# A change to a kernel

A Trainium2 kernel in Tile. Each change is traced through the code before it is run; then its result is given, and at the end why.

## The inputs

From the reference program:

~~~python
D_MODEL = 1024
BATCH = 1
SEQ = 256
DEPTH = 1
N_MEM = 256
NORM_EPS = 1e-6
NEG_INF = -1e30
MIX_WIDTH = D_MODEL
MOBA_WIDTH = MIX_WIDTH // 2
RET_WIDTH = MIX_WIDTH - MOBA_WIDTH
MOBA_HEAD_DIM = 64
MOBA_HEADS = MOBA_WIDTH // MOBA_HEAD_DIM
MOBA_BLOCK = 256
MOBA_TOPK = 3
MOBA_Q_BLOCK = 32
ROPE_THETA = 500000.0
ROPE_DIM = MOBA_HEAD_DIM // 4
RET_HEADS = 4
RET_V_DIM = RET_WIDTH // RET_HEADS
RET_QK_DIM = RET_V_DIM // 2
RET_CHUNK = 128
RET_THETA = 10000.0
CROSS_HEADS = 4
CROSS_HEAD_DIM = D_MODEL // CROSS_HEADS
D_FF = -(-8 * D_MODEL // (3 * 256)) * 256
W_MQ = MOBA_WIDTH
W_MK = MOBA_WIDTH
W_MV = MOBA_WIDTH
W_RQ = RET_HEADS * RET_QK_DIM
W_RK = RET_HEADS * RET_QK_DIM
W_RV = RET_WIDTH
W_RG = RET_WIDTH
IN_PROJ_WIDTH = W_MQ + W_MK + W_MV + W_RQ + W_RK + W_RV + W_RG
kernel_name = "hymba_moba_retnet_sandwich_layer"
_drawn_inputs = setup_inputs
def setup_inputs(seed: int = 0) -> dict:
    key = jax.random.key(seed)
    ks = jax.random.split(key, 16)
    def w(k, shape, fan_in):
        return jax.random.normal(k, shape, jnp.float32) * (fan_in ** -0.5)
    def gain(k):
        return 1.0 + 0.05 * jax.random.normal(k, (DEPTH, D_MODEL), jnp.float32)
    return {
        "x": jax.random.normal(ks[0], (BATCH, SEQ, D_MODEL), jnp.float32),
        "mem": jax.random.normal(ks[1], (BATCH, N_MEM, D_MODEL), jnp.float32),
        "g_pre_mix": gain(ks[2]),
        "w_in": w(ks[3], (DEPTH, D_MODEL, IN_PROJ_WIDTH), D_MODEL),
        "w_out": w(ks[4], (DEPTH, MIX_WIDTH, D_MODEL), MIX_WIDTH),
        "g_post_mix": gain(ks[5]),
        "g_pre_cross": gain(ks[6]),
        "g_mem": gain(ks[7]),
        "w_cq": w(ks[8], (DEPTH, D_MODEL, D_MODEL), D_MODEL),
        "w_ckv": w(ks[9], (DEPTH, D_MODEL, 2 * D_MODEL), D_MODEL),
        "w_co": w(ks[10], (DEPTH, D_MODEL, D_MODEL), D_MODEL),
        "g_post_cross": gain(ks[11]),
        "g_pre_ffn": gain(ks[12]),
        "w_gate_up": w(ks[13], (DEPTH, D_MODEL, 2 * D_FF), D_MODEL),
        "w_down": w(ks[14], (DEPTH, D_FF, D_MODEL), D_FF),
        "g_post_ffn": gain(ks[15]),
    }
def setup_inputs(seed=0):
    import zlib
    import numpy as np
    out = dict(_drawn_inputs(seed))
    spreads = {}
    factors = {}
    for name, (base, spread) in spreads.items():
        noise = np.random.default_rng([zlib.crc32(name.encode()), seed]).standard_normal(out[name].shape)
        drawn = base * np.exp(spread * noise) if base else spread * noise
        out[name] = __import__('jax').numpy.asarray(drawn.astype(out[name].dtype))
    for name, factor in factors.items():
        out[name] = (out[name] * factor).astype(out[name].dtype)
    return out
~~~

## The kernel

This version passes the check below. Parts that the changes do not touch are left out, as marked.

~~~python
from contextlib import ExitStack
import concourse.bass as bass
import concourse.tile as tile
from concourse import mybir
from concourse._compat import with_exitstack
F32 = mybir.dt.float32
F32R = mybir.dt.float32r
BF16 = mybir.dt.bfloat16
AF = mybir.ActivationFunctionType
ALU = mybir.AluOpType
AX = mybir.AxisListType
P = 128
D = 1024
EPS = 1e-6
MOBA_HEADS = 8
RET_HEADS = 4
CROSS_HEADS = 4
RING = 9
RAW = 6
FFN_Q = 64
HOMES = {0: ('hA', 'kT', None, None), 1: ('hB', 'qv', None, None), 2: ('hA', 'kT', 'ret', '21'),
         3: ('hB', 'qv', None, None), 4: ('hA', 'kT', 'ret', '12')}
SEVEN = tuple(HOMES)
ON_CHIP = (4, 3, 2, 1)
DMA_LOW = ()
HOME_LOADS = "late-pool"
USE = '0:1 0:2 1:1 1:2 r20 r21 0:5 0:6 0:3 0:7 0:4 1:5 d20 1:6 1:3 d21 1:7 d0 1:4 d1 2:1 d2 2:2 2:5 d3 2:6 2:3 d4 2:7 2:4 d5 3:1 d6 3:2 d7 3:5 d8 3:6 3:3 d9 3:7 d10 3:4 d11 4:1 d12 4:5 d13 4:2 4:6 d14 4:3 4:7 d15 4:4'.split()
SPLIT = '0:1 0:2 1:1 1:2 r20 0:5 r21 0:3 0:6 0:7 0:4 1:5 d20 1:3 1:6 d21 1:7 d0 1:4 d1 2:1 2:2 d2 2:5 2:3 d3 2:6 d4 2:7 d5 2:4 3:1 d6 3:2 d7 3:5 d8 3:3 3:6 d9 3:7 d10 3:4 d11 4:1 d12 4:2 4:5 d13 4:3 4:6 d14 4:7 d15 4:4'.split()
DOWN_END = (16, 17, 18, 19)
FIRST_OUT = (0, 512, 768, 1024)
LAST_OUT = (0, 768, 1024)
ROW_TILES = tuple(int(what[1:]) for what in USE if what[0] == "r")
ROWS_AT = FFN_Q
SEVEN_AT = ROWS_AT + 2 * len(ROW_TILES)
DOWN_AT = SEVEN_AT + 8 * len(SEVEN)
WAIT = {
    "cpb0": 2, "cpb1": 1, "cpv0": 7, "cpv1": 1, "cu0": 3, "cu1": 4, "ex_c0": 2, "ex_c1": 1, "ex_m00": 0,
    "ex_m10": 0, "ex_m11": 5, "f0_0": 8, "f0_1": 5, "g_add": 1, "g_silu": 5, "gate0": 3, "gate1": 6,
    "gp1": 5, "gp2": 0, "k_add": 0, "k_hl": 3, "lag": 2, "ret": 20, "low": 6, "mq": 0, "mb": 0, "mrow": 4, "ms": 21, "mst": 5,
    "nm_c0": 6, "nm_c1": 7, "nm_m00": 5, "nm_m10": 5, "nm_m11": 5, "pace": 58, "pv1": 2, "q_hl": 1, "ro0": 7,
    "ro1": 8, "rope_k0": 4, "rope_k1": 10, "rope_q0": 5, "rope_q1": 8, "rope_r0": 4, "rope_r1": 9, "rs": 0,
    "sc_c0": 0, "sc_c1": 0, "u0": 4, "u1": 3, "u2": 2, "u_add": 4, "u_mul": 4, "u_hl": 4, "xa_cross0": 0, "xa_cross1": 1,
    "xa_mix0": 8, "xa_mix1": 4, "near": 18, "now": 5, "sum": 3, "ts": 0, "ts0": 1, "ts1": 0, "s_silu": 4, "s_t0": 4, "s_mul": 1, "s_t1": 1, "xd": 4, "xh_cross0": 1, "xh_cross1": 1, "xh_mix0": 2, "xh_mix1": 2, "xn0": 2, "xn1": 2, "hold0": 1, "hold": 2, "hold_low": 3,
    "xs": 11, "fg0": 4, "fg1": 0, "xw_cross0": 4, "xw_cross1": 3, "xw_mix0": 4, "xw_mix1": 0,
}
WARM = 9
EARLY = 4
C_ID, C_MASK, C_MCOS, C_MSIN, C_RCOS, C_RSIN, C_DEC, C_END = 0, 128, 384, 416, 448, 576, 704, 1728
@with_exitstack
def tile_hybrid_layer(
    ctx: ExitStack,
    tc: tile.TileContext,
    gx: bass.AP,
# ... lines 54 to 60 left out
):
    nc = tc.nc
    ctx.enter_context(tc.manual_schedule())
    cpool = ctx.enter_context(tc.tile_pool(name="cpool", bufs=1))
    hlp = ctx.enter_context(tc.tile_pool(name="hlp", bufs=RING))
    rawp = ctx.enter_context(tc.tile_pool(name="rawp", bufs=RAW))
    stp = ctx.enter_context(tc.tile_pool(name="stp", bufs=1))
    t2k = ctx.enter_context(tc.tile_pool(name="t2k", bufs=7))
    p4 = ctx.enter_context(tc.tile_pool(name="p4", bufs=2))
    pt4 = ctx.enter_context(tc.tile_pool(name="pt4", bufs=3))
    actp = ctx.enter_context(tc.tile_pool(name="actp", bufs=1))
    sm = ctx.enter_context(tc.tile_pool(name="sm", bufs=12))
    psS = ctx.enter_context(tc.tile_pool(name="psS", bufs=1, space=bass.MemoryType.PSUM))
    psB = ctx.enter_context(tc.tile_pool(name="psB", bufs=3, space=bass.MemoryType.PSUM))
    psC = ctx.enter_context(tc.tile_pool(name="psC", bufs=1, space=bass.MemoryType.PSUM))
    def tok(t):
        return slice(t * P, (t + 1) * P)
    def tmp2k(name):
        return t2k.tile([P, 512], F32, tag="t2k", name=name)
    def small(name):
        return sm.tile([P, 8], F32, tag="sm", name=name)
    turn = [0]
    def accS(name, slot=None):
        if slot is None:
            slot = turn[0]
            turn[0] = (slot + 1) % 4
        return psS.tile([P, 512], F32, tag=f"S{slot}", name=name)
    def accB(name):
        return psB.tile([P, 512], F32, tag="B", name=name)
    def accC(name):
        return psC.tile([P, 4, P], F32, tag="C", name=name)
    cst = cpool.tile([P, C_DEC], F32, tag="cst", name="cst")
    gains = cpool.tile([P, 32], F32, tag="gains", name="gains")
    xg = t2k.tile([P, 512], F32, tag="t2k", name="xg")
    gp = gains.rearrange("p (g k) -> p g k", g=4)
    x_sb = cpool.tile([P, 2, D], F32, tag="x", name="x_sb")
    junk = cpool.tile([P, D], BF16, tag="junk", name="junk")
    mhalf = cpool.tile([P, 8], F32, tag="mhalf", name="mhalf")
# ... lines 99 to 103 left out
    T = {}
    rstd = {}
    emitted = set()
    def need(*keys):
        missing = [k for k in keys if k not in emitted]
        assert not missing, missing
    def st_tile(name, tag):
        T[f"{name}_k"] = stp.tile([P, 8, 512], F32R, tag=tag, name=name)
        T[name] = T[f"{name}_k"].rearrange("p k (s m) -> p s k m", s=2)
    raws, hls = {}, {}
    items = [("w", q) for q in range(FFN_Q)]
    queue = []
    sums = {}
    def load_home(engine, g, home, part, w):
        if part == 0:
            sums[(g, home)] = actp.tile([P, 2, D], F32, tag=home, name=f"sum_{home}{g}")
        engine.dma_start(sums[(g, home)][:, part, :], weights[w])
    def load_weight():
        if not queue:
            return
        q = queue.pop(0)
        kind, w = items[q][:2]
        if kind == "w":
            raws[q] = rawp.tile([P, D], F32, tag="raw", name=f"raw{q}")
            nc.sync.dma_start(raws[q], weights[w])
        else:
            for key in firsts[q]:
                if key[:2] not in follows:
                    load_home(nc.sync, *key)
            load_weight()
    homes = {}
    ringed = []
    split_at = {}
    keep = {}
    beside = {}
    firsts, follows, released = {}, {}, {}
    def free_home(q, i):
        if len(ringed) < RING or last_use[ringed[-RING]] + WAIT["lag"] <= i:
            return "hl"
        if q >= FFN_Q and ("oT", 7, 1) in emitted:
            for tag in ("qv", "kT", "ret", "hA", "hB"):
                if not keep[tag][0] - WAIT["ret"] < q <= keep[tag][1] and (tag not in homes or
                                                                           last_use[homes[tag]] + WAIT["lag"] <= i):
                    return tag
        return None
    def split_weight(q, parts=1, home="hl"):
        kind = items[q][0]
        dma_low = kind == "w" and items[q][1] - DOWN_AT in DMA_LOW
        if kind == "w":
            raw = raws.pop(q)
        else:
            g, tag, part = items[q][2:5]
            raw = sums[(g, tag)][:, part, :]
        if home == "hl":
            ringed.append(q)
            h = hlp.tile([P, 2, D], F32R, tag="hl", name=f"hl{q}")
        else:
            homes[home] = q
            h = actp.tile([P, 2, D], F32R, tag=home, name=f"hl{q}")
        w = D // parts
        for i in range(parts):
            n = slice(i * w, (i + 1) * w)
            nc.scalar.activation(h[:, 0, n], raw[:, n], AF.Copy)
            if dma_low:
                nc.scalar.activation(h[:, 1, n], h[:, 0, n].bitcast(F32), AF.Copy, scale=-1.0)
                nc.gpsimd.dma_start(h[:, 1, n], weights[items[q][1]], accum_op=ALU.add)
            else:
                nc.vector.tensor_tensor(out=h[:, 1, n], in0=raw[:, n], in1=h[:, 0, n].bitcast(F32), op=ALU.subtract)
        hls[q] = h
        split_at[q] = step_no[0]
        if kind != "w":
            plus, more = items[q][5:7]
            if plus is not None:
                nc.vector.tensor_tensor(out=raw, in0=raw, in1=sums[(g, plus)][:, part, :], op=ALU.add)
            if more is not None:
                nc.gpsimd.dma_start(raw, weights[more], accum_op=ALU.add)
            for key in released.get(q, ()):
                load_home(nc.gpsimd if HOME_LOADS == "late-pool" else nc.sync, *key)
        if kind == "w":
            load_weight()
    def inv_rms(key, ss0, ss1=None, n=1):
        v = small(f"v_{key}")
        if ss1 is None:
            nc.vector.tensor_scalar(v[:, :n], ss0, EPS, None, op0=ALU.add)
        else:
            nc.vector.tensor_scalar(v[:, :n], ss0, ss1, EPS, op0=ALU.add, op1=ALU.add)
        r = cpool.tile([P, 8], F32, tag=f"r_{key}", name=f"r_{key}")
        nc.gpsimd.tensor_tensor(out=r[:, :n], in0=v[:, :n], in1=mhalf[:, :n], op=ALU.pow)
        rstd[key] = r
        return r
    def mean_square(dst, src, n):
        nc.scalar.activation(junk[:, :n], src, AF.Square, scale=1.0 / 32.0, accum_out=dst)
    def gain_split(name, g, src, k):
        dst, cols = T[name], slice(0, 256)
        gain = (xg if name == "xT" else gains)[:, 8 * g + k:8 * g + k + 1]
        emitted.update(((name, k, 0), (name, k, 1)))
        nc.scalar.activation(dst[:, 0, k, cols], src, AF.Copy, scale=gain)
        nc.vector.scalar_tensor_tensor(dst[:, 1, k, cols], src, gain, dst[:, 0, k, cols].bitcast(F32), op0=ALU.mult,
                                       op1=ALU.subtract)
    def split4(name, k0, t, c, n=4):
        dst = T[name][:, 0] if name == "fT" else T[name]
        nc.scalar.activation(dst[:, 0, k0:k0 + n, tok(t)], c[:, :n, :], AF.Copy)
        nc.vector.tensor_tensor(out=dst[:, 1, k0:k0 + n, tok(t)], in0=c[:, :n, :],
                                in1=dst[:, 0, k0:k0 + n, tok(t)].bitcast(F32), op=ALU.subtract)
        emitted.update((name, k, t) for k in range(k0, k0 + n))
    def evac(dst, acc, r):
        nc.scalar.activation(dst, acc, AF.Copy, scale=r)
    def row_rms(key):
        T[f"R_{key}"] = cpool.tile([P, 256], F32, tag="R", name=f"R_{key}")
        c = accC(f"c_R_{key}")
        for t in range(2):
            nc.tensor.transpose(c[:, t, :], rstd[f"{key}{t}"][:, 0:1].to_broadcast([P, P]), ident)
        nc.scalar.activation(T[f"R_{key}"], c[:, 0:2, :].rearrange("p t k -> p (t k)"), AF.Copy)
    active = []
    step_no = [0]
    resumed = [0]
    def spawn(gen, wait=0):
        active.append([step_no[0] + wait, gen])
    def run_side():
        for item in list(active):
            while item[0] <= step_no[0]:
                resumed[0] += 1
                try:
                    item[0] = step_no[0] + next(item[1])
                except StopIteration:
                    active.remove(item)
                    break
    def moba_qk(kind, t, acc):
        nat = tmp2k(f"nat_{kind}{t}")
        evac(nat, acc, rstd[f"x{t}"][:, 0:1])
# ... lines 234 to 250 left out
    def softmax_unit(key, n, keys, scale, fill, row=None, finish=None, after=None):
# ... lines 252 to 258 left out
        p = p4.tile([P, D], F32, tag="p4", name=f"p_{key}")
# ... lines 260 to 279 left out
        if finish is None:
            pt = pt4.tile([P, 8, P], F32, tag="pt4", name=f"ptT_{key}")
# ... lines 282 to 293 left out
    def masked_banks(t, g):
        keys = P * (t + 1)
        mask = cst[:, C_MASK + 256 - keys:C_MASK + 256]
        T[f"s_m{t}{g}"] = [accS(f"s_m{t}{g}{e}", e) for e in range(2)]
        wide = mask[:, None, :].to_broadcast([P, 512 // keys, keys])
        one, two = [s.rearrange("p (h k) -> p h k", k=keys) for s in T[f"s_m{t}{g}"]]
        nc.scalar.activation(one, wide, AF.Copy)
        nc.vector.tensor_copy(two, wide)
        yield 0
    def moba_unit(t, g, after=None):
# ... lines 304 to 320 left out
    def moba_units():
        yield from moba_unit(0, 0, masked_banks(1, 0))
        yield WAIT["u1"]
        yield from moba_unit(1, 0, masked_banks(1, 1))
        yield WAIT["u2"]
        yield from moba_unit(1, 1)
# ... lines 327 to 399 left out
        on = tmp2k(f"on{t}")
# ... lines 401 to 405 left out
    def ret_gate(t, acc):
        sg = tmp2k(f"rsg{t}")
        nc.scalar.activation(sg, acc, AF.Silu, scale=rstd[f"x{t}"][:, 0:1])
        on = T[f"ron{t}"]
        nc.vector.tensor_tensor(out=on, in0=on, in1=sg, op=ALU.mult)
        yield WAIT[f"gate{t}"]
        c = accC(f"c_ro{t}")
        for j in range(4):
            nc.tensor.transpose(c[:, j, :], on[:, j * P:(j + 1) * P], ident)
        split4("mixT", 4, t, c)
    posts = {}
    def load_gpost(i, wait=0):
        if wait:
            yield wait
        g = cpool.tile([P, D], F32, tag="gpost", name=f"gpost{i}")
        nc.sync.dma_start(g, gpost[i:i + 1, :].to_broadcast([P, D]))
        T["gpost"] = g
        yield 0
    def post_half(stage, t, half, acc):
        key = f"{stage}{t}"
        if key not in posts:
            posts[key] = (small(f"ss_{key}"), [None, None])
        ss, cg = posts[key]
        mean_square(ss[:, half:half + 1], acc, 512)
        cg[half] = tmp2k(f"cg_{key}{half}")
        nc.vector.tensor_tensor(out=cg[half], in0=acc, in1=T["gpost"][:, half * 512:(half + 1) * 512], op=ALU.mult)
    def post_add(stage, t):
        ss, cg = posts.pop(f"{stage}{t}")
        r = inv_rms(f"p_{stage}{t}", ss[:, 0:1], ss[:, 1:2])
        for half in range(2):
            xs = x_sb[:, t, half * 512:(half + 1) * 512]
            nc.vector.scalar_tensor_tensor(xs, cg[half], r[:, 0:1], xs, op0=ALU.mult, op1=ALU.add)
    def post_and_pre(stage, t, g, dst_name, key):
# ... lines 439 to 444 left out
        dst = T[dst_name]
        src = x_sb[:, t, :]
        if stage == "cross":
            src = p4.tile([P, D], F32, tag="p4", name=f"xn{t}")
# ... lines 449 to 465 left out
        if stage == "cross" and t == 1 and SEVEN:
            spawn(token_sums(), WAIT["ts"])
    def tri(dst, a, b, start, stop):
        nc.tensor.matmul(dst, a[0], b[0], start=start, stop=False, skip_group_check=True)
        nc.tensor.matmul(dst, a[0], b[1], start=False, stop=False, skip_group_check=True)
        nc.tensor.matmul(dst, a[1], b[0], start=False, stop=stop, skip_group_check=True)
    def hi_lo(hi, lo, src):
        nc.scalar.activation(hi, src, AF.Copy)
        nc.vector.tensor_tensor(out=lo, in0=src, in1=hi.bitcast(F32), op=ALU.subtract)
    def half_tiles(name):
        return [pt4.tile([P, 4, 256], F32R, tag="pt4", name=f"{name}{i}") for i in range(2)]
    def cross_unit(t):
        def fill(s):
            qh, ql, kh, kl = T["cqh"], T["cql"], T["ckh"], T["ckl"]
            for h in range(4):
                for kk in range(2):
                    k = 2 * h + kk
                    tri(s[h // 2][:, (h % 2) * 256:(h % 2 + 1) * 256],
                        (qh[:, k, tok(t)], ql[k // 4][:, k % 4, tok(t)]), (kh[:, k, :], kl[:, k, :]), kk == 0, kk == 1)
                if h == 1:
                    yield WAIT[f"sc_c{t}"]
            emitted.add(f"cs{t}")
        def finish(b, src):
            if "pth" not in T:
                need("cs0", "cs1")
                T["pth"] = actp.tile([P, 8, 256], F32R, tag="ret", name="pth")
                T["ptl"] = half_tiles("ptl")
            hi_lo(T["pth"][:, 4 * b:4 * b + 4, tok(t)], T["ptl"][b][:, :, tok(t)], src)
            emitted.add(f"pc{t}{b}")
# ... lines 495 to 510 left out
    def ffn_gate_T(i, acc):
        buf = tmp2k(f"sg{i}")
        T[f"sg{i}"] = buf
        sg = buf[:, 0:256]
        nc.scalar.activation(sg, acc[:, 256:512], AF.Copy)
        yield WAIT["g_add"]
        nc.vector.tensor_tensor(out=sg, in0=acc[:, 0:256], in1=sg, op=ALU.add)
        yield WAIT["g_silu"]
        nc.scalar.activation(sg, sg, AF.Silu)
        emitted.add(f"sg{i}")
    def ffn_up_T(i, acc):
# ... lines 522 to 530 left out
        if i == 20:
            T["f5"] = p4.tile([P, 2, 2, 256], F32R, tag="p4", name="f5")
        dst = T["f5"] if i >= 20 else T["fT"][:, (i // 4) % 2]
# ... lines 534 to 537 left out
    def token_sums():
        T["comb"] = [(pt4 if i < 3 else p4).tile([P, 2, 4, P], F32R, tag="pt4" if i < 3 else "p4", name=f"comb{i}")
                     for i in range(4)]
        for i in range(4):
# ... lines 542 to 545 left out
            nc.vector.tensor_tensor(out=pair, in0=T["x2T"][:, 0, ks, :].bitcast(F32), in1=T["x2T"][:, 1, ks, :].bitcast(F32),
                                    op=ALU.add)
# ... lines 548 to 556 left out
            yield WAIT["ts1"]
    def token_operand(m, i):
        plain_k = {1: (2 * i, 0), 2: (2 * i + 1, 0), 4: (2 * i + 1, 1)}
        if m in plain_k:
            k, t = plain_k[m]
            return T["x2T"][:, 0, k, tok(t)], T["x2T"][:, 1, k, tok(t)]
        need(f"comb{i}")
        c = {7: 0, 5: 1, 6: 2, 3: 3}[m]
        return T["comb"][i][:, 0, c, :], T["comb"][i][:, 1, c, :]
    def f_store(g, t, f):
        c = accC(f"c_f{g}_{t}")
        for i in range(4):
            nc.tensor.transpose(c[:, i, :], f[:, i * P:(i + 1) * P], ident)
        dst = T["fT"][:, g % 2]
        nc.scalar.activation(dst[:, 0, :, tok(t)], c, AF.Copy)
        nc.vector.tensor_tensor(out=dst[:, 1, :, tok(t)], in0=c, in1=dst[:, 0, :, tok(t)].bitcast(F32), op=ALU.subtract)
        emitted.update(("fT", 4 * g + i, t) for i in range(4))
        emitted.difference_update(("fT", 4 * g - 8 + i, t) for i in range(4))
    parts = {}
    def seven_done(g, m, acc):
        if m in (1, 5, 6):
            parts[(g, m)] = tmp2k(f"s{m}_{g}")
            nc.scalar.activation(parts[(g, m)], acc, AF.Copy)
        elif m == 2:
            f = parts[(g, 1)]
            nc.vector.tensor_tensor(out=f, in0=acc, in1=f, op=ALU.add)
            yield WAIT["s_silu"]
            nc.scalar.activation(f, f, AF.Silu)
            emitted.add(("silu", g))
        elif m == 3:
            need(("silu", g))
            f = parts[(g, 6)]
            nc.vector.tensor_tensor(out=f, in0=acc, in1=f, op=ALU.subtract)
            nc.vector.tensor_tensor(out=f, in0=f, in1=parts[(g, 1)], op=ALU.mult)
            yield WAIT["s_t0"]
            f_store(g, 0, f)
        elif m == 7:
            nc.vector.tensor_tensor(out=parts[(g, 5)], in0=parts[(g, 5)], in1=acc, op=ALU.subtract)
        else:
            sg = tmp2k(f"sg1_{g}")
            nc.scalar.activation(sg, acc, AF.Silu)
            yield WAIT["s_mul"]
            nc.vector.tensor_tensor(out=sg, in0=parts[(g, 5)], in1=sg, op=ALU.mult)
            yield WAIT["s_t1"]
            f_store(g, 1, sg)
        yield 0
    def final(t, n):
        nc.sync.dma_start(out[tok(t), n], x_sb[:, t, n])
# ... lines 605 to 627 left out
    def out_done(c, t, acc):
        post_half("mix", t, c, acc)
        if c == 1:
            spawn(post_and_pre("mix", t, 1, "x1T", "x1"))
            if t == 1:
                spawn(load_gpost(1, WAIT["gp1"]))
    def k_done(i, acc):
        kf = tmp2k(f"kf{i}")[:, 0:256]
        nc.scalar.activation(kf, acc[:, 256:512], AF.Copy)
        yield WAIT["k_add"]
        nc.vector.tensor_tensor(out=kf, in0=acc[:, 0:256], in1=kf, op=ALU.add)
        nc.vector.tensor_tensor(out=kf, in0=kf, in1=T["R_mem"], op=ALU.mult)
        yield WAIT["k_hl"]
        hi_lo(T["ckh"][:, i, :], T["ckl"][:, i, :], kf)
    def cq_done(i, acc):
        qf = tmp2k(f"qf{i}")[:, 0:256]
        nc.scalar.activation(qf, acc[:, 256:512], AF.Copy)
        yield WAIT["k_add"]
        nc.vector.tensor_tensor(out=qf, in0=acc[:, 0:256], in1=qf, op=ALU.add)
        yield WAIT["k_hl"] if i < 7 else WAIT["q_hl"]
        hi_lo(T["cqh"][:, i, :], T["cql"][i // 4][:, i % 4, :], qf)
        emitted.add(f"cq{i}")
        if i == 7:
            need(*[f"cq{k}" for k in range(8)])
            for t in range(2):
                spawn(cross_unit(t), WAIT[f"cu{t}"])
    def v_done(c, t, acc):
        if "cvh" not in T:
            need("cs0", "cs1")
            T["cvh"] = actp.tile([P, 2, D], F32R, tag="kT", name="cvh")
            T["cvl"] = actp.tile([P, 2, D], F32R, tag="qv", name="cvl")
        n = slice(c * 512, (c + 1) * 512)
        r = rstd[f"mem{t}"][:, 0:1]
        evac(T["cvh"][:, t, n], acc, r)
        nc.vector.scalar_tensor_tensor(T["cvl"][:, t, n], acc, r, T["cvh"][:, t, n].bitcast(F32), op0=ALU.mult,
                                       op1=ALU.subtract)
        if t == 1:
            spawn(cross_pv(c), WAIT[f"cpv{c}"])
    def co_done(c, t, acc):
        post_half("cross", t, c, acc)
        if c == 1:
            spawn(post_and_pre("cross", t, 3, "x2T", "x2"))
            if t == 1:
                spawn(load_gpost(2, WAIT["gp2"]))
    def down_done(half, acc):
        if half == 0:
            post_half("ffn", 0, 0, acc)
            return
        ss, cg = posts.pop("ffn0")
        mean_square(ss[:, 1:2], acc, 512)
        r = inv_rms("p_ffn0", ss[:, 0:1], ss[:, 1:2])
        cg[1] = tmp2k("cg_ffn01")
        nc.vector.tensor_tensor(out=cg[1], in0=acc, in1=T["gpost"][:, 512:1024], op=ALU.mult)
        for h in range(2):
            xs = x_sb[:, 0, h * 512:(h + 1) * 512]
            nc.vector.scalar_tensor_tensor(xs, cg[h], r[:, 0:1], xs, op0=ALU.mult, op1=ALU.add)
        for a, b in zip(FIRST_OUT, FIRST_OUT[1:]):
            final(0, slice(a, b))
    ends = []
    def last_done(a, b, src):
        if not ends:
            T["cg"] = p4.tile([P, D], F32, tag="p4", name="cg_ffn1")
# ... lines 690 to 704 left out
    steps = []
    nq = [0]
    def col_steps(order, tiles, done, st, skip=0):
        count, seen = {}, {}
        for c, _ in order:
# ... lines 710 to 713 left out
        for i, t in seqs:
# ... lines 715 to 719 left out
            steps.append(("col", base + i, t, st, kp, (c, t), s == 0, s + 1 == count[c], done))
    def row_steps(tiles, done, st):
        for i in tiles:
            for half in range(2):
                steps.append(("row", nq[0], half, st, i, done))
            nq[0] += 1
    def plain(chunks):
        return [(c, kp) for c in chunks for kp in range(4)]
# ... lines 728 to 730 left out
    def mark(name):
        starts[name] = len(steps)
# ... lines 733 to 752 left out
    col_steps([(0, 0), (0, 1), (1, 0), (1, 1), (0, 2), (0, 3), (1, 2), (1, 3)], first_then, co_done, "oT")
    mark("ffn")
    def gu_done(i, acc):
        return ffn_up_T(i - 100, acc) if i >= 100 else ffn_gate_T(i, acc)
    def add(q_item):
        items.append(q_item)
        return len(items) - 1
    def seven_items(g, w0):
        b = {"11": w0, "12": w0 + 2, "21": w0 + 4, "22": w0 + 6}
        one, two, three = HOMES[g][:3]
        held = HOMES[g][3] if three else None
        here = g in ON_CHIP
        plus = {1: three if held == "12" else None, 5: two if here else None, 6: three if held == "21" else None,
                3: three if held == "12" else None}
        more = {1: "12", 5: "22", 6: "21", 3: "12"}
        chain = {m: (kind, w, home, plus.get(m), None if plus.get(m) else more.get(m))
                 for m, kind, w, home in ((1, "first", "11", one), (3, "first", "22", two), (5, "sum", None, one),
                                          (6, "sum", None, one), (7, "sum", None, two), (4, "sum", None, one))}
        if held == "21":
            chain[2] = ("first", "21", three, None, None)
        if held == "12":
            for part in range(2):
                beside[(g, one, part)] = (three, b["12"] + part)
        made = {(2, part): ("w", b["21"] + part) for part in range(2)}
        for m, (kind, source, home, plus, more) in chain.items():
            for part in range(2):
                made[(m, part)] = (kind, b[source] + part if source else None, g, home, part, plus,
                                   None if more is None else b[more] + part, m)
        return made
    def seven_step(g, m, part, q):
        acc = {1: "X", 6: "X", 7: "X", 4: "X", 2: "Z", 5: "Y", 3: "Y"}[m]
        begin = part == 0 and m in (1, 2, 5)
        steps.append(("seven", q, g, m, part, acc, begin))
    place = {}
    made = {g: seven_items(g, SEVEN_AT + 8 * n) for n, g in enumerate(SEVEN)}
    for what in SPLIT + [f"d{k}" for k in DOWN_END]:
        if what[0] == "r":
            w = ROWS_AT + 2 * ROW_TILES.index(int(what[1:]))
            place[what] = [add(("w", w + up)) for up in range(2)]
        elif what[0] == "d":
            place[what] = add(("w", DOWN_AT + int(what[1:])))
        else:
            place[what] = [add(made[int(what[0])][(int(what[2]), part)]) for part in range(2)]
# ... lines 796 to 808 left out
    for q, k in blocks:
        steps.append(("down", q, 0, k // 4, k % 4, (0, 1)))
    for half, piece in ((1, (0, 256)), (0, (0, 512)), (1, (256, 512))):
        for q, k in blocks:
            steps.append(("down", q, 1, k // 4, k % 4, (half,), piece))
    NQ = len(items)
    for tag in ("qv", "kT", "ret", "hA", "hB"):
        kept = [q for q, item in enumerate(items) if item[0] != "w" and tag in (item[3], item[5])]
        keep[tag] = (kept[0], kept[-1]) if kept else (1000, 1000)
    loads, last_read = {}, {}
    for q, item in enumerate(items):
        if item[0] == "w":
            continue
        kind, w, g, home, part, plus = item[:6]
        if kind == "first":
            firsts[q] = [(g, home, part, w)]
            if (g, home, part) in beside:
                firsts[q].append((g, beside[(g, home, part)][0], part, beside[(g, home, part)][1]))
            for key in firsts[q]:
                loads.setdefault(key[:2], []).append(key)
        for h in (home, plus):
            if h:
                last_read[(g, h)] = q
    if HOME_LOADS != "early":
        for home in ("kT", "qv", "ret", "hA", "hB"):
            users = [key for key in loads if key[1] == home]
            for a, b in zip(users, users[1:]):
                follows[b] = a
                released.setdefault(last_read[a], []).extend(sorted(loads[b], key=lambda k: k[2]))
    last_use, first_use = {}, {}
    for i, s in enumerate(steps):
        last_use[s[1]] = i
        first_use.setdefault(s[1], i)
    due = {NQ: len(steps)}
    for q in reversed(range(NQ)):
        due[q] = min(first_use[q], due[q + 1] - 1)
    after = {}
    for q, item in enumerate(items):
# ... lines 847 to 849 left out
    raws[0] = rawp.tile([P, D], F32, tag="raw", name="raw0")
    nc.scalar.dma_start(raws[0][:, 0:512], weights[0, :, 0:512])
    xr = [p4.tile([P, 4, 256], F32, tag="p4", name=f"xr{i}") for i in range(2)]
# ... lines 853 to 855 left out
    def one(n):
        return nc.const_aps.tensor(1.0, [P, n], BF16)
    for _ in range(WARM):
        nc.tensor.matmul(warm, one(P), one(512), start=True, stop=True)
    qv = actp.tile([P, 2048], F32, tag="qv", name="qv")
    T["qT"] = qv[:, 0:1024].rearrange("p (j m) -> p j m", j=4)
    T["mv"] = qv[:, 1024:2048].rearrange("p (t d) -> p t d", t=2)
    kr = actp.tile([P, 2048], F32, tag="kT", name="kr")
# ... lines 864 to 866 left out
    rvd = actp.tile([P, 2048], F32, tag="ret", name="rvd")
# ... lines 868 to 871 left out
    raws[1] = rawp.tile([P, D], F32, tag="raw", name="raw1")
# ... lines 873 to 882 left out
    def x_split(*ks):
        for k in ks:
            gain_split("xT", 0, xr[k // 4][:, k % 4, :], k)
    def mem_stats():
        mn = []
        for t in range(2):
            m = pt4.tile([P, D], F32, tag="pt4", name=f"memn{t}")
# ... lines 890 to 900 left out
    def x_load():
        for t in range(2):
            nc.sync.dma_start(x_sb[:, t, :], x[tok(t), :])
        nc.sync.dma_start(cst[:, :C_DEC], consts[:, :C_DEC])
        yield 0
    def x_stats():
        nc.vector.tensor_copy(gains, xg[:, 0:32])
        for t in range(2):
            ss = small(f"ss_x{t}")
            mean_square(ss[:, 0:1], x_sb[:, t, :], D)
            inv_rms(f"x{t}", ss[:, 0:1])
        yield 0
    def mem_split():
        mr = [p4.tile([P, 4, 256], F32, tag="p4", name=f"mr{i}") for i in range(2)]
        for i in range(2):
            nc.sync.dma_start(mr[i], memT[:, 4 * i:4 * i + 4, :])
        yield 4
        st_tile("memT", "stA")
        for k in range(8):
            gain_split("memT", 2, mr[k // 4][:, k % 4, :], k)
            yield 1
    raw = raws.pop(0)
    hls[0] = hlp.tile([P, 2, D], F32R, tag="hl", name="hl0")
    ringed.append(0)
    for c in range(2):
# ... lines 926 to 929 left out
        else:
            nc.scalar.activation(hls[0][:, 0, n], raw[:, n], AF.Copy)
        nc.vector.tensor_tensor(out=hls[0][:, 1, n], in0=raw[:, n], in1=hls[0][:, 0, n].bitcast(F32), op=ALU.subtract)
    load_weight()
    x_split(1)
    split_weight(1, 2)
    x_split(2, 3)
    opening = {4: lambda: x_split(4, 5), 7: lambda: x_split(6, 7)}
    late = {WAIT["xd"]: x_load, WAIT["xs"]: x_stats, WAIT["ms"]: mem_stats}
    pending_split = list(range(2, NQ))
    accs, downs = {}, {}
    for i, s in enumerate(steps):
        step_no[0] = i
        if i == starts["out"] - 2:
            spawn(mem_split(), 0)
        if i == starts["k"]:
            st_tile("x1T", "stB")
            T["ckh"] = actp.tile([P, 8, 256], F32R, tag="kT", name="ckh")
            T["ckl"] = actp.tile([P, 8, 256], F32R, tag="qv", name="ckl")
        if i == starts["cq"]:
            T["cqh"] = actp.tile([P, 8, 256], F32R, tag="ret", name="cqh")
# ... lines 951 to 954 left out
            st_tile("x2T", "stA")
        if i == starts["ffn"]:
            f = stp.tile([P, 2, 2, 4, 256], F32R, tag="stB", name="fT")
# ... lines 958 to 968 left out
        elif s[0] == "col":
# ... lines 970 to 974 left out
            for kk in range(2):
# ... lines 976 to 980 left out
                nc.tensor.matmul(acc, xh, h[:, 1, kk, :], start=False, stop=False)
                nc.tensor.matmul(acc, xl, h[:, 0, kk, :], start=False, stop=(last and kk == 1))
            if last:
                del accs[key]
                done(key[0], t, acc)
        elif s[0] == "row":
            _, q, half, st, nt, done = s
            if half == 0:
                accs["row"] = (accS if st == "x2T" else accB)(f"acc{i}")
            acc = accs["row"]
            if half == 0:
                need(*[(st, k, t) for k in range(8) for t in range(2)])
            wide, narrow = (range(6), ()) if half == 0 else (range(6, 8), range(8))
            if q % 2:
# ... lines 995 to 1009 left out
        elif s[0] == "down":
            _, q, t, j, kk, halves = s[:6]
            c0, c1 = s[6] if len(s) > 6 else (0, 512)
            for half in halves:
# ... lines 1014 to 1026 left out
                nc.tensor.matmul(bank, fh, wl, start=False, stop=False, skip_group_check=True)
                nc.tensor.matmul(bank, fl, wh, start=False, stop=last, skip_group_check=True)
                if last and t:
                    last_done(half * 512 + c0, half * 512 + c1, bank)
                elif last:
                    down_done(half, acc)
        elif s[0] == "seven":
            _, q, g, m, part, name, begin = s
            if begin:
                accs[(g, name)] = accB(f"{name.lower()}{g}")
            acc = accs[(g, name)]
            h = hls[q].rearrange("p s (k n) -> p s k n", k=2)
            for kk in range(2):
                xh, xl = token_operand(m, 2 * part + kk)
                end = part == 1 and kk == 1
                for n, (a, w) in enumerate(((xh, 0), (xh, 1), (xl, 0))):
                    nc.tensor.matmul(acc, a, h[:, w, kk, :], start=begin and kk == 0 and n == 0, stop=end and n == 2,
                                     skip_group_check=True)
            if part == 1:
                spawn(seven_done(g, m, accs[(g, name)]))
        if i in opening:
            opening[i]()
        if i in late:
            spawn(late[i]())
        run_side()
        quiet = resumed[0] == 0
        resumed[0] = 0
        if pending_split:
            q = pending_split[0]
            paced = q <= 2 + WAIT["pace"] * 0.01 * i
            home = free_home(q, i)
            hold = 0 <= i - starts["ffn"] + WAIT["hold0"] < WAIT["hold"] and q - s[1] > WAIT["hold_low"]
            if q >= FFN_Q:
# ... lines 1060 to 1068 left out
def _layout(inputs):
    import numpy as np
    a = {k: np.asarray(v) for k, v in inputs.items()}
    def cols(w, c0, order, n=512):
        return [w[kp * 256:(kp + 1) * 256, c0:c0 + n].reshape(2, P, n).transpose(1, 0, 2).reshape(P, 2 * n)
                for kp in order]
# ... lines 1075 to 1085 left out
    def rows(w, i):
        return [w[:, i * P:(i + 1) * P].reshape(8, P, P).transpose(1, 0, 2).reshape(P, D)]
# ... lines 1088 to 1098 left out
    def gate_up(tiles):
        return [b for i in tiles for b in rows(gu, i) + rows(gu, ff // P + i)]
    def quarter(k_half, c0):
        ks = [2 * i + k_half for i in range(4)]
        return [np.concatenate([gu[k * P:(k + 1) * P, c0:c0 + 512] for k in ks[2 * b:2 * b + 2]], axis=1) for b in range(2)]
    def seven(j):
        return [b for k_half in range(2) for c0 in (512 * j, ff + 512 * j) for b in quarter(k_half, c0)]
    blocks += gate_up(ROW_TILES)
# ... lines 1107 to 1109 left out
    weights = np.stack(blocks)
    def tiles_T(v):
        return np.ascontiguousarray(v[0].T.reshape(8, P, 256).transpose(1, 0, 2))
# ... lines 1113 to 1145 left out
def kernel(**inputs):
# ... lines 1147 to 1152 left out
    for name, v in _layout(inputs).items():
        arrays[f"in_{name}_dram"] = v
        args.append(nc.dram_tensor(f"in_{name}_dram", v.shape, _mybir.dt.from_np(v.dtype), kind="ExternalInput").ap())
    args.append(nc.dram_tensor("out_0_dram", (256, D), _mybir.dt.float32, kind="ExternalOutput").ap())
# ... lines 1157 to 1161 left out
~~~

## The check

Each version is built for the chip and then run in the instruction-level simulator with its race detector on. The run must end, and the outputs must be finite and agree with the reference within bounds. A version can fail by a data race, a semaphore race, a deadlock, NaN or inf, wrong values, a read of memory that it has not written, or a refusal by the build. The simulator fills memory that was never written with NaN and refuses most reads of bytes that still belong to an earlier tile. Tile gives a tile its slot at its first write; tiles of one tag take their slots in the order in which the code first writes them, while other ready work may be reordered; a deadlock over slots is found when the kernel is built.

## Change 1, to the kernel above

~~~diff
--- before.py
+++ after.py
@@ -18,14 +18,13 @@
 RING = 9
 RAW = 6
 FFN_Q = 64
-HOMES = {0: ('hA', 'kT', None, None), 1: ('hB', 'qv', None, None), 2: ('hA', 'kT', 'ret', '21'),
-         3: ('hB', 'qv', None, None), 4: ('hA', 'kT', 'ret', '12')}
+HOMES = {0: (None, None, None, None), 1: ('kT', 'ret', 'qv', '21'), 2: ('qv', 'kT', 'ret', '21'), 3: ('qv', 'kT', 'ret', '21'), 4: ('kT', 'qv', 'ret', '12')}
 SEVEN = tuple(HOMES)
-ON_CHIP = (4, 3, 2, 1)
+ON_CHIP = (3, 4, 2, 1)
+HOME_LOADS = "late-pool"
 DMA_LOW = ()
-HOME_LOADS = "late-pool"
-USE = '0:1 0:2 1:1 1:2 r20 r21 0:5 0:6 0:3 0:7 0:4 1:5 d20 1:6 1:3 d21 1:7 d0 1:4 d1 2:1 d2 2:2 2:5 d3 2:6 2:3 d4 2:7 2:4 d5 3:1 d6 3:2 d7 3:5 d8 3:6 3:3 d9 3:7 d10 3:4 d11 4:1 d12 4:5 d13 4:2 4:6 d14 4:3 4:7 d15 4:4'.split()
-SPLIT = '0:1 0:2 1:1 1:2 r20 0:5 r21 0:3 0:6 0:7 0:4 1:5 d20 1:3 1:6 d21 1:7 d0 1:4 d1 2:1 2:2 d2 2:5 2:3 d3 2:6 d4 2:7 d5 2:4 3:1 d6 3:2 d7 3:5 d8 3:3 3:6 d9 3:7 d10 3:4 d11 4:1 d12 4:2 4:5 d13 4:3 4:6 d14 4:7 d15 4:4'.split()
+USE = '0:1 0:2 1:1 1:2 r20 r21 0:5 0:6 0:3 0:7 0:4 d20 d21 1:5 d0 1:6 d1 1:3 d2 1:7 d3 1:4 2:1 2:2 d4 2:5 2:6 2:3 2:7 d5 2:4 3:1 3:2 d7 d9 d6 d8 3:5 3:6 3:3 3:7 d10 3:4 d11 d12 d13 d14 4:1 4:5 4:2 4:6 4:3 4:7 d15 4:4'.split()
+SPLIT = '0:1 0:2 1:1 1:2 r20 r21 0:5 0:6 0:3 0:7 0:4 d20 d21 1:5 d0 1:3 1:6 d1 1:7 d2 1:4 d3 2:1 2:2 d4 2:5 2:3 2:6 2:4 2:7 d5 3:2 3:1 d7 d6 d9 d8 3:5 3:3 3:6 3:4 3:7 d10 d12 d11 d14 d13 4:1 4:2 4:5 4:6 4:3 d15 4:7 4:4'.split()
 DOWN_END = (16, 17, 18, 19)
 FIRST_OUT = (0, 512, 768, 1024)
 LAST_OUT = (0, 768, 1024)
@@ -34,14 +33,15 @@
 SEVEN_AT = ROWS_AT + 2 * len(ROW_TILES)
 DOWN_AT = SEVEN_AT + 8 * len(SEVEN)
 WAIT = {
+    "made0": 130, "made1": 200, "kept0": 12, "kept1": 12, "gap0": 2, "gap1": 2, "spare": 1,
     "cpb0": 2, "cpb1": 1, "cpv0": 7, "cpv1": 1, "cu0": 3, "cu1": 4, "ex_c0": 2, "ex_c1": 1, "ex_m00": 0,
     "ex_m10": 0, "ex_m11": 5, "f0_0": 8, "f0_1": 5, "g_add": 1, "g_silu": 5, "gate0": 3, "gate1": 6,
-    "gp1": 5, "gp2": 0, "k_add": 0, "k_hl": 3, "lag": 2, "ret": 20, "low": 6, "mq": 0, "mb": 0, "mrow": 4, "ms": 21, "mst": 5,
+    "gp1": 5, "gp2": 0, "k_add": 0, "k_hl": 3, "lag": 2, "ret": 9, "low": 6, "mq": 0, "mb": 0, "mrow": 4, "ms": 21, "mst": 5,
     "nm_c0": 6, "nm_c1": 7, "nm_m00": 5, "nm_m10": 5, "nm_m11": 5, "pace": 58, "pv1": 2, "q_hl": 1, "ro0": 7,
     "ro1": 8, "rope_k0": 4, "rope_k1": 10, "rope_q0": 5, "rope_q1": 8, "rope_r0": 4, "rope_r1": 9, "rs": 0,
     "sc_c0": 0, "sc_c1": 0, "u0": 4, "u1": 3, "u2": 2, "u_add": 4, "u_mul": 4, "u_hl": 4, "xa_cross0": 0, "xa_cross1": 1,
-    "xa_mix0": 8, "xa_mix1": 4, "near": 18, "now": 5, "sum": 3, "ts": 0, "ts0": 1, "ts1": 0, "s_silu": 4, "s_t0": 4, "s_mul": 1, "s_t1": 1, "xd": 4, "xh_cross0": 1, "xh_cross1": 1, "xh_mix0": 2, "xh_mix1": 2, "xn0": 2, "xn1": 2, "hold0": 1, "hold": 2, "hold_low": 3,
-    "xs": 11, "fg0": 4, "fg1": 0, "xw_cross0": 4, "xw_cross1": 3, "xw_mix0": 4, "xw_mix1": 0,
+    "xa_mix0": 8, "xa_mix1": 4, "near": 18, "now": 5, "sum": 3, "ts": 2, "ts0": 1, "ts1": 3, "s_silu": 4, "s_t0": 4, "s_mul": 1, "s_t1": 1, "xd": 4, "xh_cross0": 1, "xh_cross1": 1, "xh_mix0": 2, "xh_mix1": 2, "xn0": 2, "xn1": 1, "hold0": 1, "hold": 2, "hold_low": 3,
+    "xs": 11, "fg0": 4, "fg1": 0, "xw_cross0": 4, "xw_cross1": 2, "xw_mix0": 4, "xw_mix1": 0,
 }
 WARM = 9
 EARLY = 4
@@ -70,6 +70,7 @@
     pt4 = ctx.enter_context(tc.tile_pool(name="pt4", bufs=3))
     actp = ctx.enter_context(tc.tile_pool(name="actp", bufs=1))
     sm = ctx.enter_context(tc.tile_pool(name="sm", bufs=12))
+    hbm = ctx.enter_context(tc.tile_pool(name="hbm", bufs=1, space=bass.MemoryType.DRAM))
     psS = ctx.enter_context(tc.tile_pool(name="psS", bufs=1, space=bass.MemoryType.PSUM))
     psB = ctx.enter_context(tc.tile_pool(name="psB", bufs=3, space=bass.MemoryType.PSUM))
     psC = ctx.enter_context(tc.tile_pool(name="psC", bufs=1, space=bass.MemoryType.PSUM))
@@ -118,6 +119,9 @@
         if part == 0:
             sums[(g, home)] = actp.tile([P, 2, D], F32, tag=home, name=f"sum_{home}{g}")
         engine.dma_start(sums[(g, home)][:, part, :], weights[w])
+    made_in = {}
+    def source(w):
+        return made_in[w][:] if w in made_in else weights[w]
     def load_weight():
         if not queue:
             return
@@ -125,7 +129,7 @@
         kind, w = items[q][:2]
         if kind == "w":
             raws[q] = rawp.tile([P, D], F32, tag="raw", name=f"raw{q}")
-            nc.sync.dma_start(raws[q], weights[w])
+            nc.sync.dma_start(raws[q], source(w))
         else:
             for key in firsts[q]:
                 if key[:2] not in follows:
@@ -134,21 +138,23 @@
     homes = {}
     ringed = []
     split_at = {}
-    keep = {}
+    ret_kept = [1000, 1000]
     beside = {}
     firsts, follows, released = {}, {}, {}
     def free_home(q, i):
         if len(ringed) < RING or last_use[ringed[-RING]] + WAIT["lag"] <= i:
             return "hl"
         if q >= FFN_Q and ("oT", 7, 1) in emitted:
-            for tag in ("qv", "kT", "ret", "hA", "hB"):
-                if not keep[tag][0] - WAIT["ret"] < q <= keep[tag][1] and (tag not in homes or
-                                                                           last_use[homes[tag]] + WAIT["lag"] <= i):
+            for tag in ("qv", "kT", "ret") if q < FFN_Q + 8 else ("ret",) if not ret_kept[0] - WAIT["ret"] < q <= ret_kept[1] else ():
+                if tag not in homes or last_use[homes[tag]] + WAIT["lag"] <= i:
+                    return tag
+        if q >= FFN_Q and i >= starts["ffn"] - WAIT["spare"]:
+            for tag in ("hA", "hB"):
+                if tag not in homes or last_use[homes[tag]] + WAIT["lag"] <= i:
                     return tag
         return None
     def split_weight(q, parts=1, home="hl"):
         kind = items[q][0]
-        dma_low = kind == "w" and items[q][1] - DOWN_AT in DMA_LOW
         if kind == "w":
             raw = raws.pop(q)
         else:
@@ -164,11 +170,7 @@
         for i in range(parts):
             n = slice(i * w, (i + 1) * w)
             nc.scalar.activation(h[:, 0, n], raw[:, n], AF.Copy)
-            if dma_low:
-                nc.scalar.activation(h[:, 1, n], h[:, 0, n].bitcast(F32), AF.Copy, scale=-1.0)
-                nc.gpsimd.dma_start(h[:, 1, n], weights[items[q][1]], accum_op=ALU.add)
-            else:
-                nc.vector.tensor_tensor(out=h[:, 1, n], in0=raw[:, n], in1=h[:, 0, n].bitcast(F32), op=ALU.subtract)
+            nc.vector.tensor_tensor(out=h[:, 1, n], in0=raw[:, n], in1=h[:, 0, n].bitcast(F32), op=ALU.subtract)
         hls[q] = h
         split_at[q] = step_no[0]
         if kind != "w":
@@ -574,14 +576,15 @@
         emitted.difference_update(("fT", 4 * g - 8 + i, t) for i in range(4))
     parts = {}
     def seven_done(g, m, acc):
-        if m in (1, 5, 6):
+        if m == 1:
+            accs[(g, "Z")] = accB(f"z{g}")
+            nc.scalar.activation(accs[(g, "Z")], acc, AF.Copy)
+        elif m in (5, 6):
             parts[(g, m)] = tmp2k(f"s{m}_{g}")
             nc.scalar.activation(parts[(g, m)], acc, AF.Copy)
         elif m == 2:
-            f = parts[(g, 1)]
-            nc.vector.tensor_tensor(out=f, in0=acc, in1=f, op=ALU.add)
-            yield WAIT["s_silu"]
-            nc.scalar.activation(f, f, AF.Silu)
+            f = parts[(g, 1)] = tmp2k(f"s1_{g}")
+            nc.scalar.activation(f, acc, AF.Silu)
             emitted.add(("silu", g))
         elif m == 3:
             need(("silu", g))
@@ -757,6 +760,9 @@
     def add(q_item):
         items.append(q_item)
         return len(items) - 1
+    def ready_items(w0):
+        at = {1: w0, 2: w0 + 4, 3: w0 + 6}
+        return {(m, part): ("w", at[m] + part if m in at else -(2 * m + part)) for m in range(1, 8) for part in range(2)}
     def seven_items(g, w0):
         b = {"11": w0, "12": w0 + 2, "21": w0 + 4, "22": w0 + 6}
         one, two, three = HOMES[g][:3]
@@ -781,10 +787,11 @@
         return made
     def seven_step(g, m, part, q):
         acc = {1: "X", 6: "X", 7: "X", 4: "X", 2: "Z", 5: "Y", 3: "Y"}[m]
-        begin = part == 0 and m in (1, 2, 5)
-        steps.append(("seven", q, g, m, part, acc, begin))
+        for kk in range(2):
+            steps.append(("seven", q, g, m, part, acc, part == 0 and kk == 0 and m in (1, 5), kk))
     place = {}
-    made = {g: seven_items(g, SEVEN_AT + 8 * n) for n, g in enumerate(SEVEN)}
+    made = {g: seven_items(g, SEVEN_AT + 8 * n) if HOMES[g][0] else ready_items(SEVEN_AT + 8 * n)
+            for n, g in enumerate(SEVEN)}
     for what in SPLIT + [f"d{k}" for k in DOWN_END]:
         if what[0] == "r":
             w = ROWS_AT + 2 * ROW_TILES.index(int(what[1:]))
@@ -812,9 +819,9 @@
         for q, k in blocks:
             steps.append(("down", q, 1, k // 4, k % 4, (half,), piece))
     NQ = len(items)
-    for tag in ("qv", "kT", "ret", "hA", "hB"):
-        kept = [q for q, item in enumerate(items) if item[0] != "w" and tag in (item[3], item[5])]
-        keep[tag] = (kept[0], kept[-1]) if kept else (1000, 1000)
+    kept = [q for q, item in enumerate(items) if item[0] != "w" and "ret" in (item[3], item[5])]
+    if kept:
+        ret_kept[:] = kept[0], kept[-1]
     loads, last_read = {}, {}
     for q, item in enumerate(items):
         if item[0] == "w":
@@ -830,7 +837,7 @@
             if h:
                 last_read[(g, h)] = q
     if HOME_LOADS != "early":
-        for home in ("kT", "qv", "ret", "hA", "hB"):
+        for home in ("kT", "qv", "ret"):
             users = [key for key in loads if key[1] == home]
             for a, b in zip(users, users[1:]):
                 follows[b] = a
@@ -910,6 +917,17 @@
             mean_square(ss[:, 0:1], x_sb[:, t, :], D)
             inv_rms(f"x{t}", ss[:, 0:1])
         yield 0
+    def block_sums(part):
+        w0 = SEVEN_AT + 8 * SEVEN.index(0) + part
+        a = actp.tile([P, 2, D], F32, tag="hA", name=f"pa{part}")
+        b = actp.tile([P, 2, D], F32, tag="hB", name=f"pb{part}")
+        for dst, w in ((a[:, 0], w0), (a[:, 1], w0 + 2), (b[:, 0], w0 + 6), (b[:, 1], w0 + 4)):
+            nc.sync.dma_start(dst, weights[w])
+        yield WAIT[f"kept{part}"]
+        for m, dst, other in ((5, a[:, 0], a[:, 1]), (7, a[:, 1], b[:, 0]), (6, b[:, 0], a[:, 0]), (4, b[:, 1], b[:, 0])):
+            nc.vector.tensor_tensor(out=dst, in0=dst, in1=other, op=ALU.add)
+            yield WAIT[f"gap{part}"]
+            nc.sync.dma_start(made_in[-(2 * m + part)][:], dst)
     def mem_split():
         mr = [p4.tile([P, 4, 256], F32, tag="p4", name=f"mr{i}") for i in range(2)]
         for i in range(2):
@@ -935,6 +953,9 @@
     split_weight(1, 2)
     x_split(2, 3)
     opening = {4: lambda: x_split(4, 5), 7: lambda: x_split(6, 7)}
+    for m in (5, 7, 6, 4):
+        for part in range(2):
+            made_in[-(2 * m + part)] = hbm.tile([P, D], F32, tag=f"s{m}{part}", name=f"s{m}{part}")
     late = {WAIT["xd"]: x_load, WAIT["xs"]: x_stats, WAIT["ms"]: mem_stats}
     pending_split = list(range(2, NQ))
     accs, downs = {}, {}
@@ -986,7 +1007,7 @@
         elif s[0] == "row":
             _, q, half, st, nt, done = s
             if half == 0:
-                accs["row"] = (accS if st == "x2T" else accB)(f"acc{i}")
+                accs["row"] = accB(f"acc{i}")
             acc = accs["row"]
             if half == 0:
                 need(*[(st, k, t) for k in range(8) for t in range(2)])
@@ -1031,23 +1052,25 @@
                 elif last:
                     down_done(half, acc)
         elif s[0] == "seven":
-            _, q, g, m, part, name, begin = s
+            _, q, g, m, part, name, begin, kk = s
             if begin:
                 accs[(g, name)] = accB(f"{name.lower()}{g}")
             acc = accs[(g, name)]
             h = hls[q].rearrange("p s (k n) -> p s k n", k=2)
-            for kk in range(2):
-                xh, xl = token_operand(m, 2 * part + kk)
-                end = part == 1 and kk == 1
-                for n, (a, w) in enumerate(((xh, 0), (xh, 1), (xl, 0))):
-                    nc.tensor.matmul(acc, a, h[:, w, kk, :], start=begin and kk == 0 and n == 0, stop=end and n == 2,
-                                     skip_group_check=True)
-            if part == 1:
+            xh, xl = token_operand(m, 2 * part + kk)
+            end = part == 1 and kk == 1
+            for n, (a, w) in enumerate(((xh, 0), (xh, 1), (xl, 0))):
+                nc.tensor.matmul(acc, a, h[:, w, kk, :], start=begin and n == 0, stop=end and n == 2,
+                                 skip_group_check=True)
+            if end:
                 spawn(seven_done(g, m, accs[(g, name)]))
         if i in opening:
             opening[i]()
         if i in late:
             spawn(late[i]())
+        for part in range(2):
+            if i == WAIT[f"made{part}"]:
+                spawn(block_sums(part))
         run_side()
         quiet = resumed[0] == 0
         resumed[0] = 0
~~~

### Trace

1. Hunks in order.
- HOMES, ON_CHIP, USE, SPLIT: g=0 loses its homes; the others use kT/qv/ret; block order changes.
- WAIT: new `made0` 130, `made1` 200, `kept*` 12, `gap*` 2, `spare` 1; `ret`, `ts`, `ts1`, `xn1`, `xw_cross1` change.
- New DRAM pool `hbm`; `made_in` and `source(w)`; `load_weight` reads through `source`.
- `free_home`: `ret_kept` replaces `keep`; hA/hB become spare homes from `starts["ffn"] - 1`.
- `split_weight` drops the `dma_low` branch.
- `seven_done`: m=1 copies X into a new B bank Z; m=2 applies Silu from Z into a t2k tile.
- `ready_items`: g=0 blocks 4 to 7 carry negative indices.
- `seven_step`: one step per kk; `begin` only for m in (1, 5).
- `kept`, `follows`: narrowed to ret, and to kT/qv/ret.
- `block_sums`: fills hA/hB, adds, stores to DRAM tiles. Eight `hbm` tiles are created.
- Rows on x2T move from S tags to tag B. The main loop spawns `block_sums` at steps 130 and 200.

2. `dma_low` removal. `DMA_LOW = ()` made that branch dead, so the remaining `nc.vector.tensor_tensor` is what already ran. Closed.

3. Z seed. Does a matmul with start=False add to a value that ACT wrote? The Trainium skill's PSUM page says ACT writes leave the written bits alone, and a matmul without the first flag adds where the bit is set. The bank therefore needs bits set on all 512 columns by its last matmul user. Printed B users such as X and Y write `acc` whole, 512 columns on 128 partitions, with a start at their first matmul. The row accumulators begin in a left-out section, but their `wide` group writes all 512 columns. Nothing printed leaves a bit clear. No fault is shown here.

4. Algebra of m=1 and m=2. Before: Silu(Z + M1), with the add on DVE. Now: Z seeded with M1, m=2 accumulated, Silu from the bank. The same value results. `parts[(g, 1)]` is set at m=2, and m=3 reads it after `need(("silu", g))`. The order 0:1 0:2 ... 0:3 holds in USE. Closed by that order.

5. B slots (3). X0 lives from 0:1 to 0:4, because m=6, 7 and 4 continue on X; X1 lives from 1:1 to 1:4. The sequence is X0, Z0, X1; Z1 takes Z0's slot after its Silu. The gate accumulator of row 20 takes Z1's slot, and its up accumulator follows. `ffn_gate_T` reads the second half at once and the first half after `g_add` = 1 step, so the next row accumulator is first written in program order before that read is issued. For the up tile the wait names `u_add` = 4, but its lines are left out. If DVE order were strictly program order, the row-21 gate add could stand in front of the row-20 up add that frees the slot, which would be a cycle. Under `tc.manual_schedule()` it is, but the up tile's lines are left out, so this stays possible and not certain.

6. DRAM tiles: who writes each byte before its first read? The only writer is `nc.sync.dma_start(made_in[-(2 * m + part)][:], dst)` inside `block_sums(part)`, which is spawned at step 130 (part 0) or 200 (part 1). After `yield WAIT["kept0"]` = 12 comes the first add, at step 142; after `gap0` = 2 comes the store of block 5 part 0, at 144. Then blocks 7, 6 and 4 are stored at 146, 148 and 150. For part 1 the times are 212 for the add, 214 for the store of block 5, then 216, 218 and 220.

7. When are they read? `FFN_Q = 64` items precede the FFN. In-projection width 3072 gives 6 chunks of 4 blocks, 24 items. Out, k, v, cq and co have 8 items each, 40. The sum 64 agrees with the constant. A col item is used once per t, two steps, since `steps.append(("col", base + i, t, ...` carries one t and the body runs both kk. A row item has two halves, two steps. So `starts["ffn"]` is near 128. `col_steps` is partly left out, but the body shape and the pace rule `q <= 2 + 0.58*i`, which reaches q=64 at i=107, agree with that.

8. FFN steps from about 128. The groups 0:1 0:2 1:1 1:2 are 8 items of 2 steps, ending at 144. r20 and r21 are 4 items of 2 steps, ending at 152. Then 0:5 part 0 is used at about 152-153 and part 1 at about 154-155. In SPLIT order these are q = 64 + 8 + 4 = 76 and 77. A matmul on `hls[77]` at about step 154 needs `split_weight(77)` by then, which pops `raws[77]`, which needs `load_weight` to have issued `nc.sync.dma_start(raws[q], source(w))` earlier still.

9. First trip. `w` = -(2*5+0) = -10 is a key of `made_in`, because the tiles are created before the loop, so `source` yields the DRAM tile. With RAW = 6 buffers and 9 ring slots, q=76 is loaded about when q=70 is split, which the ring permits once q=61 is used, around step 124. The store comes at 144, so part 0 is probably read early as well.

10. Part 1, item 77, `w` = -11. The load is issued before step 154 and its only store is issued at step 214. This gap of 60 steps does not depend on lookahead. Could a dependency make the load wait? In program order no write exists yet, so there is nothing to be ordered after; the later store would merely wait for the read. Middle item 0:7 part 1: USE puts 0:6, 0:3 and 0:7 at 156-160, 160-164 and 164-168, against a store at 216. Last item 0:4 part 1: use at about 170-171, store at 220. All four part 1 blocks are read unwritten.

11. Could the step count be wrong enough to rescue it? Part 1 would need the FFN to start later than about step 188. The 64 items would then need almost three steps each, which the printed row halves and col t values do not give.

12. hA/hB. Spare homes open at step 128, while `block_sums(0)` claims the same one-slot tags at 130 and `block_sums(1)` at 200. `homes` does not record this. Tile orders the slot handover, but the SP queue may wait for a split's last matmul with later weight loads behind it. A stall is possible but not proved.

13. `actp` shapes are [P, 2, D] F32, 8 KiB, the same as `sum_*`. DVE adds SBUF operands on equal partitions, and DMA from SBUF to DRAM is legal. Closed.

14. Weighing. The read of `made_in[-11]` roughly 60 steps before its only store is met on every schedule that follows the printed step structure; the simulator's fill is NaN there, and the tile has no first write when it is read. The slot cycle in B and the stall on hA/hB are only possible. The forecast is a refused or poisoned read of memory never written.

Verdict before the run: it reads memory that it has not written, or goes out of bounds (chance of passing: 10 in 100).

### Result

The version deadlocked.

~~~text
DeadlockException: Deadlock detected!
Tile hl65_2031 (needed by I-2032, InstActivation from kernel.py::172) is waiting for a slot of tag 'qv' of pool 'actp' (bufs=1); all of that tag's slots are held by sum_qv1_2008.
Tile acc123_2102 (needed by I-2103, InstMatmult from kernel.py::1001) is waiting for a slot of tag 'B' of pool 'psB' (bufs=3); all of that tag's slots are held by acc113_1944, acc115_2013, acc121_2089.
Tile raw75_2045 (needed by I-2046, InstDMACopy from kernel.py::132) is waiting for a slot of tag 'raw' of pool 'rawp' (bufs=6); all of that tag's slots are held by raw65_1845, raw66_1905, raw67_1941, raw72_2011, raw73_2023, raw74_2034.
If the tiles on a line above must be live at the same time, raise bufs= for their tag or give some of them another tag.
  line 1180, in kernel: with _tile.TileContext(nc) as tc:
~~~

## Trying a fix

`hl65` waits for `qv`, held by `sum_qv1`. Items 68 to 71 (1:1, 1:2) load kT and qv before `raw72`, hence before item 65 is split; `free_home` still offers both until `q < FFN_Q + 8`, and the sum's readers are split only after 65. `raw75` waits for `raw65`; `acc123` likely for evacuations behind `hl65`. That `for tag` line set it off. Only ret may be lent. Likely similar slips: ret 9 lends ret up to item 82 although split 88 adds `sum_ret1`; `block_sums` at 130 and 200 shares hA/hB with `free_home` from 128 and stores after the reads of trace steps 9 and 10; x2T rows share B with live X0 and X1. The repair tried here takes guard 20, sums stored before item 67 is split, and S banks.

~~~diff
--- before.py
+++ after.py
@@ -34,8 +34,8 @@
 DOWN_AT = SEVEN_AT + 8 * len(SEVEN)
 WAIT = {
-    "made0": 130, "made1": 200, "kept0": 12, "kept1": 12, "gap0": 2, "gap1": 2, "spare": 1,
+    "made0": 64, "made1": 88, "kept0": 12, "kept1": 12, "gap0": 2, "gap1": 2, "spare": 1,
     "cpb0": 2, "cpb1": 1, "cpv0": 7, "cpv1": 1, "cu0": 3, "cu1": 4, "ex_c0": 2, "ex_c1": 1, "ex_m00": 0,
     "ex_m10": 0, "ex_m11": 5, "f0_0": 8, "f0_1": 5, "g_add": 1, "g_silu": 5, "gate0": 3, "gate1": 6,
-    "gp1": 5, "gp2": 0, "k_add": 0, "k_hl": 3, "lag": 2, "ret": 9, "low": 6, "mq": 0, "mb": 0, "mrow": 4, "ms": 21, "mst": 5,
+    "gp1": 5, "gp2": 0, "k_add": 0, "k_hl": 3, "lag": 2, "ret": 20, "low": 6, "mq": 0, "mb": 0, "mrow": 4, "ms": 21, "mst": 5,
     "nm_c0": 6, "nm_c1": 7, "nm_m00": 5, "nm_m10": 5, "nm_m11": 5, "pace": 58, "pv1": 2, "q_hl": 1, "ro0": 7,
     "ro1": 8, "rope_k0": 4, "rope_k1": 10, "rope_q0": 5, "rope_q1": 8, "rope_r0": 4, "rope_r1": 9, "rs": 0,
@@ -146,5 +146,5 @@
             return "hl"
         if q >= FFN_Q and ("oT", 7, 1) in emitted:
-            for tag in ("qv", "kT", "ret") if q < FFN_Q + 8 else ("ret",) if not ret_kept[0] - WAIT["ret"] < q <= ret_kept[1] else ():
+            for tag in ("ret",) if not ret_kept[0] - WAIT["ret"] < q <= ret_kept[1] else ():
                 if tag not in homes or last_use[homes[tag]] + WAIT["lag"] <= i:
                     return tag
@@ -1008,5 +1008,5 @@
             _, q, half, st, nt, done = s
             if half == 0:
-                accs["row"] = accB(f"acc{i}")
+                accs["row"] = (accS if st == "x2T" else accB)(f"acc{i}")
             acc = accs["row"]
             if half == 0:
~~~

No split of an FFN item can now ask for kT or qv while a block sum holds it. The sums are stored by steps 84 and 108, before item 67 can be split, and hA/hB are free again before 128. Restoring S for the x2T rows leaves the third B bank to Z and Y. Risks are a left-out use of hA/hB near step 64, fewer homes so that a split comes too late, and the seeded Z bank. Chance of passing: 62 in 100.

The patched version passed the check.

The run confirms that the patched version builds and runs cleanly in the simulator; it was not run on a chip. It cures the deadlock, gives up lending kT and qv to items 64 to 71 and tag B for x2T rows, and proves none of the other three edits (`made0` and `made1`, `ret`, the row tag) alone. With guard 20 items 69 to 71 can no longer take ret either. "up to item 82" is false: `item[5]` counts 1:5, item 88, so 79. `source(w)` still asserts no store; an assert there belongs.

## Why change 1 failed

A single-slot tag may be lent to a split block only if the tile that holds the tag before it can reach its last use without waiting for that block's split. Here `sum_qv1` took `qv` before `hl65`, and its readers come after the split of item 65. `free_home` checks `homes`, where block sums are not recorded, so its range test has to keep them apart. Before the change `keep` held that range for every tag; the changed line keeps it for ret alone, and below item 72 tests it for no tag, and the new `HOMES[1]` uses kT and qv from items 68 and 70.

On a chip. The build stops while the instructions are being ordered, so no program exists and nothing reaches a chip.

The trace in hindsight. No step traced the branch of `free_home` that lends `qv`, `kT` and `ret`. Step 1 says "`ret_kept` replaces `keep`", and step 12 examines only hA/hB. Whether qv and kT stayed guarded was not asked; numbering SPLIT would have shown the overlap.

Step 9 ties the load of item 76 to the split of 70. Items 68 to 71 use no raw buffer, and in the message raw74 is numbered just after `hl65`. So the load of item 76 comes with the split of 67, and that of item 77 with the split of 72. The early read in steps 6 to 11 is well founded, but the build stopped first and no run showed it. In the patched version the last store comes at step 108; the order rests on step numbers alone.

Step 5 suspected tag B around the FFN rows. The waiting bank belongs to an earlier step, 123, so the message does not bear on that suspicion. The patch moves those rows back to the S tags, and no run tested that alone.

To carry over. When a change moves long-lived tiles onto single-slot tags or narrows the test that lends those tags out, number the items and check for each lent block whether another owner of the tag is allocated before it and released only after it.
